# A change to a kernel

A Trainium2 kernel in raw Bass for eight cores. Each change is traced through the code before it is run; then its result is given, and at the end why.

## The reference

~~~python
import math
import jax, jax.numpy as jnp
from jax import lax
import numpy as np
D_MODEL = 1024
BATCH = 32
SEQ = 2048
DEPTH = 1
MIX_WIDTH = D_MODEL
POOL_WIDTH = MIX_WIDTH // 2
POOL_WINDOWS = (2, 4, 8, 16)
POOL_GROUPS = len(POOL_WINDOWS)
POOL_CH = POOL_WIDTH // POOL_GROUPS
SGU_WIDTH = MIX_WIDTH - POOL_WIDTH
SGU_HEADS = 4
SGU_HD = SGU_WIDTH // SGU_HEADS
CHUNK = 128
IN_COLS = POOL_WIDTH + 2 * SGU_WIDTH
D_FF = int(math.ceil((8 * D_MODEL / 3) / 256) * 256)
LN_EPS = 1e-5
DEEPNORM_ALPHA = float((2.0 * DEPTH) ** 0.25)
DEEPNORM_BETA = float((8.0 * DEPTH) ** -0.25)
kernel_name = "hybrid_pool_sgu_deepnorm_layer"
def layer_norm(x, g, b):
    xf = x.astype(jnp.float32)
    mu = jnp.mean(xf, axis=-1, keepdims=True)
    var = jnp.mean(jnp.square(xf - mu), axis=-1, keepdims=True)
    out = (xf - mu) * lax.rsqrt(var + LN_EPS)
    return (out * g.astype(jnp.float32) + b.astype(jnp.float32)).astype(x.dtype)
def causal_multiscale_pool(xp):
    S = xp.shape[1]
    xf = xp.astype(jnp.float32)
    cs0 = jnp.pad(jnp.cumsum(xf, axis=1), ((0, 0), (1, 0), (0, 0)))
    pos = jnp.arange(1, S + 1, dtype=jnp.int32)
    outs = []
    for g, w in enumerate(POOL_WINDOWS):
        sl = slice(g * POOL_CH, (g + 1) * POOL_CH)
        c = cs0[..., sl]
        lower = jnp.pad(c, ((0, 0), (w - 1, 0), (0, 0)))[:, :S]
        cnt = jnp.minimum(pos, w).astype(jnp.float32)[None, :, None]
        outs.append((c[:, 1:] - lower) / cnt - xf[..., sl])
    return jnp.stack(outs, axis=2)
def spatial_gating(z, ln_g, ln_b, w_s, b_s):
    B, S, _ = z.shape
    u, v = z[..., :SGU_WIDTH], z[..., SGU_WIDTH:]
    v = layer_norm(v, ln_g, ln_b)
    v = v.reshape(B, S // CHUNK, CHUNK, SGU_HEADS, SGU_HD)
    mask = jnp.tril(jnp.ones((CHUNK, CHUNK), dtype=w_s.dtype))
    ws = w_s * mask[None]
    mixed = jnp.einsum('hts,bnshd->bnthd', ws, v)
    mixed = mixed + jnp.transpose(b_s)[None, None, :, :, None]
    return u * mixed.reshape(B, S, SGU_WIDTH)
def swiglu_ffn(h, w_gate_up, w_down):
    gu = jnp.einsum('bsd,df->bsf', h, w_gate_up)
    gate, up = gu[..., :D_FF], gu[..., D_FF:]
    return jnp.einsum('bsf,fd->bsd', jax.nn.silu(gate) * up, w_down)
def setup_inputs(seed: int = 0) -> dict:
    key = jax.random.key(seed)
    ks = jax.random.split(key, 16)
    f32 = jnp.float32
    def nrm(k, shape, scale):
        return jax.random.normal(k, shape, f32) * scale
    return {
        "x": jax.random.normal(ks[0], (BATCH, SEQ, D_MODEL), f32),
        "w_in": nrm(ks[1], (DEPTH, D_MODEL, IN_COLS), D_MODEL ** -0.5),
        "pool_w": nrm(ks[2], (DEPTH, POOL_GROUPS, POOL_CH, POOL_CH), POOL_CH ** -0.5),
        "pool_scale": 1.0 + nrm(ks[3], (DEPTH, POOL_WIDTH), 0.1),
        "sgu_ln_g": 1.0 + nrm(ks[4], (DEPTH, SGU_WIDTH), 0.01),
        "sgu_ln_b": nrm(ks[5], (DEPTH, SGU_WIDTH), 0.01),
        "sgu_w": nrm(ks[6], (DEPTH, SGU_HEADS, CHUNK, CHUNK), CHUNK ** -0.5),
        "sgu_b": 1.0 + nrm(ks[7], (DEPTH, SGU_HEADS, CHUNK), 0.01),
        "w_out": nrm(ks[8], (DEPTH, MIX_WIDTH, D_MODEL), MIX_WIDTH ** -0.5 * DEEPNORM_BETA),
        "ln1_g": 1.0 + nrm(ks[9], (DEPTH, D_MODEL), 0.01),
        "ln1_b": nrm(ks[10], (DEPTH, D_MODEL), 0.01),
        "w_gate_up": nrm(ks[11], (DEPTH, D_MODEL, 2 * D_FF), D_MODEL ** -0.5),
        "w_down": nrm(ks[12], (DEPTH, D_FF, D_MODEL), D_FF ** -0.5 * DEEPNORM_BETA),
        "ln2_g": 1.0 + nrm(ks[13], (DEPTH, D_MODEL), 0.01),
        "ln2_b": nrm(ks[14], (DEPTH, D_MODEL), 0.01),
    }
def reference(x, w_in, pool_w, pool_scale, sgu_ln_g, sgu_ln_b, sgu_w, sgu_b,
              w_out, ln1_g, ln1_b, w_gate_up, w_down, ln2_g, ln2_b):
    B, S, _ = x.shape
    alpha = jnp.asarray(DEEPNORM_ALPHA, dtype=x.dtype)
    for l in range(DEPTH):
        proj = jnp.einsum('bsd,dc->bsc', x, w_in[l])
        xp = proj[..., :POOL_WIDTH]
        zg = jax.nn.gelu(proj[..., POOL_WIDTH:], approximate=False)
        pooled = causal_multiscale_pool(xp)
        pool_out = jnp.einsum('bsgc,gcd->bsgd', pooled, pool_w[l].astype(jnp.float32))
        pool_out = (pool_out.reshape(B, S, POOL_WIDTH) * pool_scale[l]).astype(x.dtype)
        sgu_out = spatial_gating(zg, sgu_ln_g[l], sgu_ln_b[l], sgu_w[l], sgu_b[l])
        mix = jnp.concatenate([pool_out, sgu_out], axis=-1)
        mix = jnp.einsum('bsc,cd->bsd', mix, w_out[l])
        h = layer_norm(alpha * x + mix, ln1_g[l], ln1_b[l])
        x = layer_norm(alpha * h + swiglu_ffn(h, w_gate_up[l], w_down[l]), ln2_g[l], ln2_b[l])
    return x
~~~

## The kernel

This version passes the check below. Parts that the changes do not touch are left out, as marked.

~~~python
import numpy as np
from contextlib import ExitStack
import concourse.bass as bass
import concourse.mybir as mybir
from concourse.bass_utils import run_bass_kernel_spmd
F32 = mybir.dt.float32
F16 = mybir.dt.float16
AF = mybir.ActivationFunctionType
ALU = mybir.AluOpType
N_CORES = 8
D = 1024
SEQ = 2048
TOK = 4 * SEQ
T = 1024
NT = TOK // T
DFF = 2816
NJ = DFF // 128
NH = NJ // 2
ALPHA = float(2.0 ** 0.25)
EPS = 1e-5
# ... lines 21 to 23 left out
def span(region, lo, hi):
    return [(region, i) for i in range(lo // GRAN, (hi + GRAN - 1) // GRAN)]
class Sched:
# ... lines 27 to 31 left out
        self.eng, self.fn, self.dur, self.kind, self.nbytes = [], [], [], [], []
        self.deps = []
        self.last_write = {}
        self.reads = {}
# ... lines 36 to 65 left out
    def task(self, eng, fn, reads=(), writes=(), excl=(), dur=0.2):
        return self._add(eng, fn, list(reads) + list(excl), list(writes) + list(excl), dur, "op", 0)
    def dma(self, q, out, in_, reads=(), writes=(), nbytes=524288, is_out=False):
        def fn(e):
            return e.dma_start(out=out, in_=in_)
        t = self._add(q, fn, list(reads), list(writes), 0.1 if q == "sp" else 1.0, "dma", nbytes)
        if is_out:
            self.out_dmas.append(t)
        return t
# ... lines 75 to 78 left out
    def schedule(self):
# ... lines 80 to 90 left out
        due = [0.0] * n
# ... lines 92 to 110 left out
        while count < n:
# ... lines 112 to 144 left out
            for u in users[t]:
                left[u] -= 1
                lat = self.LAT if (self.eng[u] != e or self.kind[t] == "dma") else 0.05
                ready[u] = max(ready[u], fin + lat)
# ... lines 149 to 154 stand in the diff
    def build(self, eng_sems, dma_sems):
        pos = {}
# ... lines 157 to 174 left out
        for e in self.ENGS:
            waited = {}
            prog = []
            for t in self.order[e]:
# ... lines 179 to 188 left out
                if self.kind[t] == "dma" and sem_last[t][1] > 0:
# ... lines 190 to 193 left out
                for k, (sem, val) in best.items():
                    waited[k] = val
                    prog.append(("wait", sem, val))
                prog.append(("op", self.fn[t], pos[t][0], 1 if self.kind[t] == "op" else 16))
            self.prog[e] = prog
        last = {}
        for t in self.out_dmas:
            sem, val = pos[t]
            if id(sem) not in last or last[id(sem)][1] < val:
                last[id(sem)] = (sem, val)
        for sem, val in last.values():
            self.prog["sp"].append(("wait", sem, val))
# ... lines 206 to 211 left out
def build_nc():
    nc = bass.Bass("TRN2", target_bir_lowering=False)
    def din(name, shape):
        return nc.dram_tensor(name, list(shape), F32, kind="ExternalInput").ap()
# ... lines 216 to 225 left out
    w_outp_d = din("w_outp", [128, 4, D])
# ... lines 227 to 233 left out
    w_gu_d = din("w_gate_up", [NJ, 128, 2048])
# ... lines 235 to 237 left out
    out_d = nc.dram_tensor("out", [TOK, D], F32, kind="ExternalOutput").ap()
    scr_gu = nc.dram_tensor("scr_gu", [NJ, 128, 3584], F16, kind="Internal").ap()
    scr_dn = nc.dram_tensor("scr_dn", [7, 128, NH * 512], F16, kind="Internal").ap()
    scr_in = nc.dram_tensor("scr_in", [6, 128, 2048], F16, kind="Internal").ap()
    scr_out = nc.dram_tensor("scr_out", [4, 128, 2048], F16, kind="Internal").ap()
    with ExitStack() as es:
        def sb(name, shape, dt):
            return es.enter_context(nc.sbuf_tensor("sb_" + name, list(shape), dt))
        aR = sb("a", [128, 2 * NJ * 512], F16)
        hT = sb("hT", [128, 7 * 2048], F16)
        H = sb("h", [128, 12, D], F32)
        M = sb("mix", [128, 8, T], F16)
        XS = sb("xs", [128, 8192], F16)
        ring = sb("ring", [128, 7 * 2048], F16)
        g1B = sb("g1B", [128, D], F32)
        b1B = sb("b1B", [128, D], F32)
        g2B = sb("g2B", [128, D], F32)
        b2B = sb("b2B", [128, D], F32)
        Bsg = sb("Bsg", [128, 4, 128], F32)
        wsT = sb("wsT", [128, 4, 128], F16)
        ident = sb("ident", [128, 128], F16)
        g1T = sb("g1T", [128, 8], F32)
        b1T = sb("b1T", [128, 8], F32)
        sgT = sb("sgT", [128, 4], F32)
        scaleT = sb("scaleT", [128, 4], F32)
# ... lines 263 to 269 stand in the diff
        ps = es.enter_context(nc.psum_tensor("ps", [128, 8, 512], F32))
        eng_sems = {e: es.enter_context(nc.semaphore("sem_" + e)) for e in Sched.ENGS}
        dma_sems = {"sp": [es.enter_context(nc.semaphore(f"dsem_sp{i}")) for i in range(24)],
                    "pool": [es.enter_context(nc.semaphore(f"dsem_pool{i}")) for i in range(12)]}
        S = Sched()
        def fv(region, byte_lo, n):
            return region[:, byte_lo // 2: byte_lo // 2 + 2 * n].bitcast(F32)
        def hv(region, byte_lo, n):
            return region[:, byte_lo // 2: byte_lo // 2 + n]
        def bk(b):
            return [("ps", b)]
        def D1(n):
            return 0.15 + n / 960.0
        def D2(n):
            return 0.07 + n / 1920.0
        def A1(n, ptr=0, acc=0):
            return 0.18 + n / 1200.0 + 0.093 * ptr + 0.1 * acc
        def mm(items, bank_i, rd, ncol=512, wr=()):
            def f(t):
                for o, l, r, s0, s1 in items:
                    ins = t.matmul(o, lhsT=l, rhs=r, start=s0, stop=s1, skip_group_check=True)
                return ins
            S.task("pe", f, reads=rd, writes=wr, excl=bk(bank_i), dur=len(items) * (0.216 if ncol == 512 else 0.056))
        def tt(out, in0, in1, op, rd, wr, dur, excl=(), eng="dve"):
            S.task(eng, lambda v: v.tensor_tensor(out=out, in0=in0, in1=in1, op=op),
                   reads=rd, writes=wr, excl=excl, dur=dur)
        def stt(out, in0, scalar, in1, op0, op1, rd, wr, dur, excl=(), accum=None):
            def f(v):
                if accum is None:
                    return v.scalar_tensor_tensor(out=out, in0=in0, scalar=scalar, in1=in1, op0=op0, op1=op1)
                return v.scalar_tensor_tensor(out=out, in0=in0, scalar=scalar, in1=in1, op0=op0, op1=op1,
                                              accum_out=accum)
            S.task("dve", f, reads=rd, writes=wr, excl=excl, dur=dur + (0.1 if accum is not None else 0))
        def ts(out, in0, s1, s2, op0, op1, rd, wr, dur, eng="dve", excl=()):
            S.task(eng, lambda v: v.tensor_scalar(out=out, in0=in0, scalar1=s1, scalar2=s2, op0=op0, op1=op1),
                   reads=rd, writes=wr, dur=dur, excl=excl)
        def act(out, in_, func, rd, wr, dur, excl=(), bias=None, scale=None, accum=None):
            def f(a):
                kw = {}
                if bias is not None:
                    kw["bias"] = bias
                if scale is not None:
                    kw["scale"] = scale
                if accum is not None:
                    kw["accum_out"] = accum
                return a.activation(out=out, in_=in_, func=func, **kw)
            S.task("act", f, reads=rd, writes=wr, excl=excl, dur=dur)
        def load(dst, src, name, q="sp", nbytes=None, rd=()):
            S.dma(q, dst, src, reads=rd, writes=name, nbytes=nbytes or 65536)
        XW = 16384
        KX = [span("xs", 0, XW)]
        def x_keys(half):
            return [("xs", i) for k in range(8)
                    for i in range((k * 2048 + half * 1024) // GRAN, (k * 2048 + half * 1024 + 1024) // GRAN)]
        Xv = XS[:, :].rearrange("p (k t) -> p k t", k=8)
        def load_x(mt):
            if mt >= NT:
# ... lines 327 to 333 stand in the diff
            ring_n[0] += 1
            return s
        def rk(s, lo=0, hi=4096):
            return span("ring", s * 4096 + lo, s * 4096 + hi)
        def rw(s, lo=0, hi=2048):
            return ring[:, s * 2048 + lo: s * 2048 + hi]
        def chunk_load(src, n, key, cast=False):
            s = ring_slot()
            S.dma("pool" if cast else "sp", rw(s, 0, n), src, reads=[] if cast else key if type(key) is list else [key],
                  writes=rk(s, 0, 2 * n), nbytes=256 * n * (2 if cast else 1))
            return s
        def row_slot(mt, b):
            if b >= 4:
                return b
            return b if mt % 2 == 0 else 8 + b
        def hk(s, dh=None):
            if dh is None:
                return span("h", s * 4096, s * 4096 + 4096)
            return span("h", s * 4096 + dh * 2048, s * 4096 + dh * 2048 + 2048)
        def load_rows(mt, b):
            s = row_slot(mt, b)
# ... lines 355 to 368 stand in the diff
            stt(H[:, s, :], H[:, s, :], st[:, row, 5:6], bB[:], ALU.mult, ALU.add,
                hk(s) + [("st", row, 5), bk_], hk(s), 1.28)
        A_HALF = NJ * 1024
        def ak(lo, hi):
# ... lines 373 to 389 stand in the diff
            return span("mix", k * 2048 + lo * 2, k * 2048 + hi * 2)
        HB = {"B11": 0, "B21": 1, "B22": 2, "T1": 3, "T2": 4, "T3": 5, "T4": 6}
# ... lines 392 to 398 left out
        def bank():
            b = bank_i[0] % 8
            bank_i[0] += 1
            return b
# ... lines 403 to 405 left out
        def fetch_in(mt, c):
            if mt == 0:
                in_chunks[c] = chunk_load(w_in_d[c], 2048, None, cast=True)
            elif mt == 1:
                s = in_chunks[c]
                S.dma("sp", scr_in[c], rw(s), reads=rk(s, 0, 4096) + [("ev", 0, 20 + 2 * c)], writes=[("scr_in", c)])
                return s
            else:
                return chunk_load(scr_in[c], 2048, ("scr_in", c))
            return in_chunks[c]
        def setup_early():
            load(ident[:], ident_d, ["ident"], q="pool")
            load(sgT[:], sgT_d, ["sgT"], nbytes=2048)
            load(scaleT[:], scaleT_d, ["scaleT"], nbytes=2048)
            load(cw[:], cw_d, ["cw"], nbytes=32768)
            load(g1T[:], g1T_d, ["g1T"], nbytes=4096)
            load(b1T[:], b1T_d, ["b1T"], nbytes=4096)
            load(fv(hT, 0, 512).rearrange("p (h t) -> p h t", h=4), sguwT_d, span("hT", 0, 2048), nbytes=262144)
            load(fv(hT, 2048, 512).rearrange("p (h t) -> p h t", h=4), maskT_d, span("hT", 2048, 4096), nbytes=262144)
            load(hv(hT, 4096, 512), sbB_d, span("hT", 4096, 5120), q="pool", nbytes=262144)
            load(fv(hT, 5120, 512).rearrange("p (h t) -> p h t", h=4), bsB_d, span("hT", 5120, 7168), nbytes=262144)
            load(fv(hT, 7168, 512).rearrange("p (g c) -> p g c", g=4), poolwT_d, span("hT", 7168, 9216), nbytes=262144)
            load(hv(hT, 10240, 4096).rearrange("p (g c) -> p g c", g=4), w_outp_d, span("hT", 10240, 18432), q="pool",
                 nbytes=2 << 20)
            Hs = H[:, 8:10, :].rearrange("p a c -> p (a c)").bitcast(F16).rearrange("p (d h c) -> p d h c", d=2, h=4)
            load(Hs, w_outs_d, hk(8) + hk(9), q="pool", nbytes=2 << 20)
            tt(wsT[:].rearrange("p h t -> p (h t)"), fv(hT, 0, 512), fv(hT, 2048, 512), ALU.mult,
               span("hT", 0, 4096), ["wsT"], D1(512))
# ... lines 434 to 437 left out
        def setup_late():
            load(g1B[:], g1B_d, ["g1B"], nbytes=524288, rd=[("ev", 1, 1)])
            load(b1B[:], b1B_d, ["b1B"], nbytes=524288, rd=[("ev", 1, 1)])
            load(g2B[:], g2B_d, ["g2B"], nbytes=524288, rd=[("ev", 1, 1)])
            load(b2B[:], b2B_d, ["b2B"], nbytes=524288, rd=[("ev", 1, 1)])
        def fold_v(dh):
            return hv(hT, 18432 + dh * 4096, 2048), span("hT", 18432 + dh * 4096, 22528 + dh * 4096)
        def Hs_v(dh):
            v = H[:, 8:10, :].rearrange("p a c -> p (a c)").bitcast(F16)
            return v[:, dh * 2048:(dh + 1) * 2048], span("h", 8 * 4096 + dh * 4096, 8 * 4096 + dh * 4096 + 4096)
        def setup_pe():
            b = bank()
            mm([(ps[:, b, h * 128:(h + 1) * 128], hv(hT, 4096, 512)[:, h * 128:(h + 1) * 128], wsT[:, h, :], True, True)
                for h in range(4)], b, span("hT", 4096, 5120) + ["wsT"], 128)
            tt(Bsg[:].rearrange("p h t -> p (h t)"), ps[:, b, :], fv(hT, 5120, 512), ALU.add,
               span("hT", 5120, 7168), ["Bsg"], D1(512), excl=bk(b))
            fold = hv(hT, 18432, 4096).rearrange("p (d g c) -> p d g c", d=2, g=4)
            for dh in range(2):
                for g in range(4):
                    b = bank()
                    mm([(ps[:, b, :], hv(hT, 9216, 512)[:, g * 128:(g + 1) * 128],
                         hv(hT, 10240, 4096)[:, g * 1024 + dh * 512: g * 1024 + dh * 512 + 512], True, True)], b,
                       span("hT", 9216, 18432))
                    o = 18432 + dh * 4096 + g * 1024
                    act(fold[:, dh, g, :], ps[:, b, :], AF.Copy, [], span("hT", o, o + 1024), A1(512), excl=bk(b))
        def in_stage(mt, prev):
            odd = mt % 2
            def vmm(b, sl):
                bi = bank()
# ... lines 467 to 494 stand in the diff
                mv = M[:, 4 + h, half * 512:half * 512 + 512]
                mkk = mk(4 + h, half * 512, half * 512 + 512)
                uo = U_O + h * 2048 + half * 1024
                stt(mv.rearrange("p (q t) -> p q t", q=4), ps[:, bi, :].rearrange("p (q t) -> p q t", q=4),
                    sgT[:, h:h + 1], Bsg[:, h:h + 1, :].broadcast_to([128, 4, 128]), ALU.mult, ALU.add,
                    ["Bsg", "sgT"], mkk, D1(512), excl=bk(bi))
                tt(mv, mv, uv[:, h, half * 512:half * 512 + 512], ALU.mult, mkk + ak(uo, uo + 1024), mkk, D2(512))
            sl = [fetch_in(mt, 0), fetch_in(mt, 1)]
            for b in range(8):
                vmm(b, sl)
# ... lines 505 to 523 stand in the diff
                for half in range(2):
                    bi = cmm(g, half, s)
                    act(xp[:, g, 16 + half * 512:16 + half * 512 + 512], ps[:, bi, :], AF.Copy, [],
                        xpk(g, 16 + half * 512, 16 + half * 512 + 512), A1(512), excl=bk(bi))
                if odd:
                    S.task("pool", lambda e, g=g: e.tensor_copy(out=xp[:, g, 0:16], in_=halo[:, g, :]),
                           reads=[("halo", g)], writes=xpk(g, 0, 16), dur=0.3)
# ... lines 531 to 537 left out
                S.task("dve", lambda v, g=g, w=w, init=init: v.tensor_tensor_scan(
                    out=yv, data0=xp[:, g, 16:1040], data1=xp[:, g, 16 - w:1040 - w], initial=init,
                    op0=ALU.add, op1=ALU.subtract),
                    reads=xpk(g, 0, 1040) + ([("ylast", g)] if odd else []), writes=yk, dur=2.2)
                if not odd:
                    S.task("dve", lambda v, g=g: v.tensor_copy(out=ylast[:, g:g + 1], in_=yv[:, T - 1:T]),
                           reads=yk, writes=[("ylast", g)], dur=0.1)
# ... lines 545 to 562 stand in the diff
            if half == 1:
                for a, b in ((0, 2), (2, 4)):
                    d = D2(1024)
# ... lines 566 to 573 left out
        def out_stage(mt):
# ... lines 575 to 595 left out
            if mt == 0:
                for i in range(4):
                    v = (fold_v, Hs_v)[i % 2](i // 2)
# ... lines 599 to 645 stand in the diff
                w = ring[:, gw(s, blk): gw(s, blk) + 512].rearrange("p (k f) -> p k f", k=4)
                h = hTv(bn_).rearrange("p (k t) -> p k t", k=4)
                mm([(ps[:, bi, :], w[:, k, :], h[:, k, :], first and k == 0, k == 3) for k in range(4)], bi,
# ... lines 649 to 651 left out
            def P(name, j):
# ... lines 653 to 678 left out
                elif name == 3:
                    prod(j, 6, "B22", xb, False)
                    act(l2, ps[:, xb, :], AF.Silu, [], sk(l2o, 1024), A1(512), excl=bk(xb))
                    tt(a2, a2, l2, ALU.mult, a2k + sk(l2o, 1024), a2k, D2(512))
                elif name == 4:
# ... lines 684 to 696 stand in the diff
            def o(x):
                return x + f0 * 1024
            tt(hv(dreg, o(dst_o), n), hv(aR, o(a_o[1]), n) if a_o[0] == "a" else hv(hT, o(a_o[1]), n), hv(aR, o(b_o), n),
               op, span(a_o[0], o(a_o[1]), o(a_o[1]) + 2 * n) + ak(o(b_o), o(b_o) + 2 * n),
               span(dname, o(dst_o), o(dst_o) + 2 * n), D2(n))
        A11, A12, A21, A22 = a_off(0, 0), a_off(0, NH), a_off(1, 0), a_off(1, NH)
        E1 = 12288
        KSPLIT = ((0, 2), (2, 4), (4, 6), (6, 8), (8, 10), (10, 11))
        XB = (5, 6, 7, 4)
        YB = (0, 1, 2, 3)
        def dn_row_stt(b, mt, dh, bi, first, final):
            s = row_slot(mt, b)
            row = 16 + b
            hh = H[:, s, dh * 512:(dh + 1) * 512]
# ... lines 711 to 780 stand in the diff
            for dh in range(2):
                for k0, k1 in ((0, 2), (2, 4), (4, 6), (6, 8), (8, 10), (10, 11)):
# ... lines 783 to 789 left out
                    for b in range(8):
                        bi = banks[b]
                        items, rd = [], []
                        for k, x in fs:
                            f = k + NH * (x if dh == 0 else 1 - x)
                            o = a_off(b // 4, f) + (b % 4) * 256
# ... lines 796 to 807 stand in the diff
                reg = H[:, s0:s0 + 2, :].rearrange("p a c -> p (a c)").bitcast(F16)
                base = s0 * 4096
# ... lines 810 to 820 left out
                for p_, i in ((0, 0), (1, 1), (2, 2), (5, 3), (3, 4), (4, 5), (6, 6)):
                    S.dma("sp", scr_dn[p_, :, k * 512:(k + 1) * 512], v(i), reads=kk(i),
                          writes=[("scr_dnp", p_, k)], nbytes=131072)
        def drain(g):
# ... lines 825 to 838 stand in the diff
            drain(dn)
            if mt + 1 < NT:
# ... lines 841 to 850 stand in the diff
                    dn_prep(0)
        S.schedule()
        S.build(eng_sems, dma_sems)
# ... lines 854 to 886 left out
def kernel(x, w_in, pool_w, pool_scale, sgu_ln_g, sgu_ln_b, sgu_w, sgu_b,
# ... lines 888 to 894 left out
    wu = wi[:, :, 512:1024].reshape(8, 128, 2, 256).transpose(2, 1, 0, 3).reshape(2, 128, 2048)
    wp = wi[:, :, 0:512].reshape(8, 128, 2, 256).transpose(2, 1, 0, 3).reshape(2, 128, 2048)
# ... lines 897 to 903 stand in the diff
        "w_in": f(np.concatenate([wv, wu, wp], axis=0)),
        "pool_wT": f(f(pool_w)[0].transpose(2, 0, 1)),
        "scaleT": f(f(pool_scale)[0].reshape(4, 128).T),
# ... lines 907 to 923 left out
        in_maps.append(dict(shared, x=xc, xT=xT))
# ... lines 925 to 929 left out
~~~

## The check

Each version is built for the chip and then run in the instruction-level simulator with its race detector on. The run must end, and the outputs must be finite and agree with the reference within bounds. A version can fail by a data race, a semaphore race, a deadlock, NaN or inf, wrong values, a read of memory that it has not written, or a refusal by the build. The simulator fills memory that was never written with NaN and refuses most reads of bytes that still belong to an earlier tile.

## Change 1, to the kernel above

~~~diff
--- before.py
+++ after.py
@@ -149,6 +149,7 @@
                 if left[u] == 0 and self.eng[u] != "pe":
                     avail[self.eng[u]].add(u)
         self.order = order
+        self.due = due
         self.done = done
         self.makespan = max(done)
         self.ideal_end = clock
@@ -263,7 +264,7 @@
         cw = sb("cw", [128, 4, 16], F32)
         halo = sb("halo", [128, 4, 16], F16)
         ylast = sb("ylast", [128, 4], F32)
-        nhalf = sb("nhalf", [128, 1], F32)
+        nhalf = sb("nhalf", [128, 8], F32)
         st = sb("st", [128, 24, 8], F32)
         stv = sb("stv", [128, 8, 12], F32)
         junk = sb("junk", [128, D], F16)
@@ -327,7 +328,7 @@
                 return
             for half in range(2):
                 S.dma("pool", Xv[:, :, half * 512:(half + 1) * 512], xT_d[mt, :, :, half * 512:(half + 1) * 512],
-                      writes=x_keys(half), nbytes=2 << 20)
+                      reads=[("evd", mt - 2, 2 + 2 * half)], writes=x_keys(half), nbytes=2 << 20)
         ring_n = [1]
         def ring_slot():
             s = ring_n[0] % NRING
@@ -355,14 +356,22 @@
             r0 = mt * T + b * 128
             S.dma("sp", H[:, s, :], x_d[r0:r0 + 128, :], reads=[("ev", 0, 8 + b)] if mt == 0 else [],
                   writes=hk(s), nbytes=524288)
-        def ln_stats(row, s, out16, out16_keys):
-            nm, ssq, ve, rs = (st[:, row, c:c + 1] for c in (2, 3, 4, 5))
+        def ln_square(row, s):
+            nm, ssq = st[:, row, 2:3], st[:, row, 3:4]
             ts(nm, st[:, row, 0:1], st[:, row, 1:2], -1.0 / D, ALU.add, ALU.mult,
                [("st", row, 0), ("st", row, 1)], [("st", row, 2)], 0.12)
-            act(out16, H[:, s, :], AF.Square, hk(s) + [("st", row, 2)], out16_keys + [("st", row, 3)],
-                A1(D, 1, 1), bias=nm, accum=ssq)
-            ts(ve, ssq, 1.0 / D, EPS, ALU.mult, ALU.add, [("st", row, 3)], [("st", row, 4)], 0.3, eng="pool")
-            tt(rs, ve, nhalf[:, 0:1], ALU.pow, [("st", row, 4), "nhalf"], [("st", row, 5)], 0.8, eng="pool")
+            act(junk[:], H[:, s, :], AF.Square, hk(s) + [("st", row, 2)], ["junk", ("st", row, 3)],
+                A1(D, 1, 1) + 0.1, bias=nm, accum=ssq)
+        def ln_rstd(r0, n, z):
+            def col(c):
+                return st[:, r0:r0 + n, c:c + 1]
+            def ck(c):
+                return [("st", r, c) for r in range(r0, r0 + n)]
+            ts(col(4), col(3), 1.0 / D, EPS, ALU.mult, ALU.add, ck(3), ck(4), 0.5, eng="pool")
+            tt(col(5), col(4), nhalf[:, 0:n].rearrange("p (n o) -> p n o", o=1), ALU.pow, ck(4) + ["nhalf"], ck(5), 0.95,
+               eng="pool")
+            if z:
+                tt(col(6), col(2), col(5), ALU.mult, ck(2) + ck(5), ck(6), 0.5, eng="pool")
         def ln_affine(row, s, gB, bB, gk, bk_):
             stt(H[:, s, :], H[:, s, :], st[:, row, 2:3], gB[:], ALU.add, ALU.mult,
                 hk(s) + [("st", row, 2), gk], hk(s), 1.27)
@@ -373,17 +382,18 @@
             return span("a", lo, hi)
         def a_off(half, f):
             return half * A_HALF + f * 1024
-        XP_O, XP_W = 14208, 1040
-        Y_O = 10112
+        XP_O, XP_W = 12288, 1280
+        Y_O = 8192
         U_O = A_HALF + 14336
         Z_O = A_HALF + 6144
-        Z16_O = 0
-        GV_O = A_HALF
         xp = hv(aR, XP_O, 4 * XP_W).rearrange("p (g t) -> p g t", g=4)
         yv = fv(aR, Y_O, T)
         uv = hv(aR, U_O, 4 * T).rearrange("p (h t) -> p h t", h=4)
         zv = hv(aR, Z_O, 8 * 512).rearrange("p (b c) -> p b c", b=8)
-        z16 = hv(aR, Z16_O, 4 * D).rearrange("p (b c) -> p b c", b=4)
+        z16_at = [("a", i * 2048) for i in range(4)] + [("hT", 24576), ("hT", 26624), ("a", A_HALF), ("a", A_HALF + 2048)]
+        def z16(b):
+            r, o = z16_at[b]
+            return hv(aR if r == "a" else hT, o, D), span(r, o, o + 2048)
         def xpk(g, lo, hi):
             return ak(XP_O + g * XP_W * 2 + lo * 2, XP_O + g * XP_W * 2 + hi * 2)
         def mk(k, lo, hi):
@@ -467,28 +477,35 @@
                 mm([(ps[:, bi, :], Xv[:, k, b * 128:(b + 1) * 128],
                      rw(sl[k // 4], (k % 4) * 512, (k % 4) * 512 + 512), k == 0, k == 7) for k in range(8)], bi,
                    x_keys(b // 4) + rk(sl[0], 0, 4096) + rk(sl[1], 0, 4096), wr=[("ev", mt, b)])
-                go = GV_O + (b % 2) * 2048
-                gv = fv(aR, go, 512)
-                act(gv, ps[:, bi, :], AF.Gelu, [], ak(go, go + 2048), A1(512), excl=bk(bi))
-                S.task("dve", lambda v: v.bn_stats(out=stv[:, b, 0:6], in_=gv), reads=ak(go, go + 2048),
+                go = 12288 + (b % 4) * 2048
+                gv = fv(hT, go, 512)
+                gk = span("hT", go, go + 2048)
+                act(gv, ps[:, bi, :], AF.Gelu, [], gk, A1(512), excl=bk(bi))
+                S.task("dve", lambda v: v.bn_stats(out=stv[:, b, 0:6], in_=gv), reads=gk,
                        writes=[("stv", b, 0)], dur=D1(512))
                 S.task("dve", lambda v: v.bn_aggr(out=stv[:, b, 6:8], in_=stv[:, b, 0:6]), reads=[("stv", b, 0)],
                        writes=[("stv", b, 1)], dur=0.2)
-                ts(stv[:, b, 8:9], stv[:, b, 7:8], 1.0, EPS, ALU.mult, ALU.add, [("stv", b, 1)], [("stv", b, 2)], 0.3,
-                   eng="pool")
-                tt(stv[:, b, 9:10], stv[:, b, 8:9], nhalf[:, 0:1], ALU.pow, [("stv", b, 2), "nhalf"],
-                   [("stv", b, 3)], 0.8, eng="pool")
-                zo = Z_O + b * 1024
-                ts(zv[:, b, :], gv, stv[:, b, 6:7], stv[:, b, 9:10], ALU.subtract, ALU.mult,
-                   ak(go, go + 2048) + [("stv", b, 1), ("stv", b, 3)], ak(zo, zo + 1024), D2(512))
+                if b % 2 == 1:
+                    p0 = b - 1
+                    def col(c):
+                        return stv[:, p0:p0 + 2, c:c + 1]
+                    def ck(c):
+                        return [("stv", p0, c), ("stv", p0 + 1, c)]
+                    ts(col(8), col(7), 1.0, EPS, ALU.mult, ALU.add, ck(1), ck(2), 0.5, eng="pool")
+                    tt(col(9), col(8), nhalf[:, 0:2].rearrange("p (n o) -> p n o", o=1), ALU.pow, ck(2) + ["nhalf"],
+                       ck(3), 0.95, eng="pool")
+                    for x in (p0, b):
+                        go = 12288 + (x % 4) * 2048
+                        zo = Z_O + x * 1024
+                        ts(zv[:, x, :], fv(hT, go, 512), stv[:, x, 6:7], stv[:, x, 9:10], ALU.subtract, ALU.mult,
+                           span("hT", go, go + 2048) + [("stv", x, 1), ("stv", x, 3)], ak(zo, zo + 1024), 0.42)
             def cmm(c, half, s):
                 bi = bank()
                 w = rw(s).rearrange("p (k c) -> p k c", k=8)
                 mm([(ps[:, bi, :], w[:, k, (c % 2) * 128:(c % 2) * 128 + 128], Xv[:, k, half * 512:half * 512 + 512],
                      k == 0, k == 7) for k in range(8)], bi, x_keys(half) + rk(s, 0, 4096), wr=[("ev", mt, 8 + 2 * (c % 4) + half)] if c < 4 else ())
                 return bi
-            def sgu(h, half):
-                bi = bank()
+            def sgu(h, half, bi):
                 mm([(ps[:, bi, q * 128:(q + 1) * 128], zv[:, half * 4 + q, h * 128:(h + 1) * 128], wsT[:, h, :],
                      True, True) for q in range(4)], bi,
                    ak(Z_O + half * 4096, Z_O + half * 4096 + 4096) + ["wsT"], 128)
@@ -505,19 +522,7 @@
             if mt == 0:
                 setup_pe()
             if prev is not None:
-                ln1_z(prev, 0)
-                transposes(prev, 0)
-                ln1_z(prev, 1)
-            for c in range(4):
-                if c % 2 == 0:
-                    s = fetch_in(mt, 2 + c // 2)
-                for half in range(2):
-                    bi = cmm(c, half, s)
-                    uo = U_O + c * 2048 + half * 1024
-                    act(uv[:, c, half * 512:half * 512 + 512], ps[:, bi, :], AF.Gelu, [], ak(uo, uo + 1024), A1(512),
-                        excl=bk(bi))
-            if prev is not None:
-                transposes(prev, 1)
+                ln1_z(prev)
             for g in range(4):
                 if g % 2 == 0:
                     s = fetch_in(mt, 4 + g // 2)
@@ -545,18 +550,29 @@
                     tt(yv[:, 0:16], yv[:, 0:16], cw[:, g, :], ALU.mult, yk + ["cw"], yk, 0.12)
                 stt(M[:, g, :], xp[:, g, 16:1040], -float(w), yv, ALU.mult, ALU.add, yk + xpk(g, 16, 1040),
                     mk(g, 0, T), D1(T))
-            for half in range(2):
-                for h in range(4):
-                    sgu(h, half)
+            if prev is not None:
+                transposes(prev, 0)
+            for c in range(4):
+                if c == 3 and prev is not None:
+                    transposes(prev, 1)
+                if c % 2 == 0:
+                    s = fetch_in(mt, 2 + c // 2)
+                for half in range(2):
+                    bi = cmm(c, half, s)
+                    uo = U_O + c * 2048 + half * 1024
+                    act(uv[:, c, half * 512:half * 512 + 512], ps[:, bi, :], AF.Gelu, [], ak(uo, uo + 1024), A1(512),
+                        excl=bk(bi))
+            return [lambda b, h=h, half=half: sgu(h, half, b) for half in range(2) for h in range(4)]
         def transposes(mt, half):
-            for k in range(8):
+            for k in (0, 4, 1, 5, 2, 6, 3, 7):
                 bi = bank()
                 pv = ps[:, bi, :].bitcast(F16)
-                def f(t, k=k, pv=pv):
+                zs = [z16(half * 4 + q) for q in range(4)]
+                def f(t, k=k, pv=pv, zs=zs):
                     for q in range(4):
-                        ins = t.transpose(pv[:, q * 128:(q + 1) * 128], z16[:, q, k * 128:(k + 1) * 128], ident[:])
+                        ins = t.transpose(pv[:, q * 128:(q + 1) * 128], zs[q][0][:, k * 128:(k + 1) * 128], ident[:])
                     return ins
-                S.task("pe", f, reads=ak(Z16_O, Z16_O + 8192) + ["ident"], excl=bk(bi), dur=4 * 0.056)
+                S.task("pe", f, reads=[x for z in zs for x in z[1]] + ["ident"], excl=bk(bi), dur=4 * 0.056)
                 n = ("B11", "T3")[half] if k < 4 else ("B21", "B22")[half]
                 act(hTv(n, k % 4, k % 4 + 1), pv[:, 0:512], AF.Identity, ["g1T", "b1T"], hTk(n, k % 4, k % 4 + 1),
                     A1(512, 2), excl=bk(bi), scale=g1T[:, k:k + 1], bias=b1T[:, k:k + 1])
@@ -599,47 +615,54 @@
                     S.dma("sp", scr_out[i], v[0], reads=v[1] + [("ev", 0, 16 + i)], writes=[("scr_out", i)])
             ln1_stats(mt)
         def ln1_stats(mt):
+            for half in range(2):
+                for b in range(half * 4, half * 4 + 4):
+                    ln_square((mt % 2) * 8 + b, row_slot(mt, b))
+                ln_rstd((mt % 2) * 8 + half * 4, 4, True)
+        def ln1_z(mt):
             for b in range(8):
-                row = (mt % 2) * 8 + b
-                ln_stats(row, row_slot(mt, b), junk[:], ["junk"])
-                tt(st[:, row, 6:7], st[:, row, 2:3], st[:, row, 5:6], ALU.mult, [("st", row, 2), ("st", row, 5)],
-                   [("st", row, 6)], 0.3, eng="pool")
-        def ln1_z(mt, half):
-            for b in range(half * 4, half * 4 + 4):
                 s = row_slot(mt, b)
                 row = (mt % 2) * 8 + b
-                zo = Z16_O + (b % 4) * 2048
-                act(z16[:, b % 4, :], H[:, s, :], AF.Identity, hk(s) + [("st", row, 5), ("st", row, 6)],
-                    ak(zo, zo + 2048), A1(D, 2), scale=st[:, row, 5:6], bias=st[:, row, 6:7])
+                z, zk = z16(b)
+                act(z, H[:, s, :], AF.Identity, hk(s) + [("st", row, 5), ("st", row, 6)], zk,
+                    A1(D, 2), scale=st[:, row, 5:6], bias=st[:, row, 6:7])
         def ln1_affines(mt):
             for b in range(8):
                 ln_affine((mt % 2) * 8 + b, row_slot(mt, b), g1B, b1B, "g1B", "b1B")
         S1O, S2O, S4O, SL1O, SL2O = 0, 4096, 8192, 12288, 14336
-        def gu_products(mt):
+        def gu_products(mt, sgus):
             info = {}
             def gw(s, i):
                 return s * 3584 + i * 512
             def start(j):
                 s = j % 4
-                if mt == 0:
-                    blk = [ring[:, gw(s, i): gw(s, i) + 512] for i in range(7)]
-                    def bkk(i, n=1):
-                        return span("ring", 2 * gw(s, i), 2 * gw(s, i) + n * 1024)
-                    for i, c in ((0, 0), (4, 1024)):
-                        S.dma("pool", ring[:, gw(s, i): gw(s, i) + 1024], w_gu_d[j, :, c:c + 1024],
-                              writes=bkk(i, 2), nbytes=1 << 19)
-                    d = D2(512)
-                    tt(blk[3], blk[4], blk[5], ALU.add, bkk(4) + bkk(5), bkk(3), d)
-                    tt(blk[4], blk[0], blk[4], ALU.subtract, bkk(0) + bkk(4), bkk(4), d)
-                    tt(blk[2], blk[3], blk[0], ALU.subtract, bkk(3) + bkk(0), bkk(2), d)
-                    tt(blk[6], blk[1], blk[2], ALU.subtract, bkk(1) + bkk(2), bkk(6), d)
-                    S.dma("sp", scr_gu[j], ring[:, gw(s, 0): gw(s, 0) + 3584], reads=bkk(0, 7),
-                          writes=[("scr_gu", j)], nbytes=917504)
+                def bkk(i, n=1):
+                    return span("ring", 2 * gw(s, i), 2 * gw(s, i) + n * 1024)
+                def bl(i, n=1):
+                    return ring[:, gw(s, i): gw(s, i) + n * 512]
+                def gk(*ii):
+                    return [("scr_gu", j, i) for i in ii]
+                if mt <= 1:
+                    for i, c in ((0, 0), (5, 1024)):
+                        if mt == 0:
+                            S.dma("pool", bl(i, 2), w_gu_d[j, :, c:c + 1024], writes=bkk(i, 2), nbytes=1 << 19)
+                            S.dma("sp", scr_gu[j, :, i * 512:(i + 2) * 512], bl(i, 2), reads=bkk(i, 2),
+                                  writes=gk(i, i + 1), nbytes=1 << 18)
+                        else:
+                            S.dma("sp", bl(i, 2), scr_gu[j, :, i * 512:(i + 2) * 512], reads=gk(i, i + 1),
+                                  writes=bkk(i, 2), nbytes=1 << 18)
+                    d = 0.42
+                    tt(bl(3), bl(6), bl(5), ALU.add, bkk(5, 2), bkk(3), d)
+                    tt(bl(4), bl(0), bl(6), ALU.subtract, bkk(0) + bkk(6), bkk(4), d)
+                    tt(bl(2), bl(3), bl(0), ALU.subtract, bkk(3) + bkk(0), bkk(2), d)
+                    tt(bl(6), bl(1), bl(2), ALU.subtract, bkk(1, 2), bkk(6), d)
+                    if mt == 1:
+                        S.dma("sp", scr_gu[j, :, 1024:2560], bl(2, 3), reads=bkk(2, 3), writes=gk(2, 3, 4), nbytes=393216)
+                        S.dma("sp", scr_gu[j, :, 3072:3584], bl(6), reads=bkk(6), writes=gk(6), nbytes=131072)
                 else:
                     for i, n in ((0, 3), (3, 4)):
-                        S.dma("sp", ring[:, gw(s, i): gw(s, i) + n * 512], scr_gu[j, :, i * 512:(i + n) * 512],
-                              reads=[("scr_gu", j)], writes=span("ring", 2 * gw(s, i), 2 * gw(s, i) + n * 1024),
-                              nbytes=n * 131072)
+                        S.dma("sp", bl(i, n), scr_gu[j, :, i * 512:(i + n) * 512], reads=gk(*range(i, i + n)),
+                              writes=bkk(i, n), nbytes=n * 131072)
                 info[j] = s
             def prod(j, blk, bn_, bi, first):
                 s = info[j]
@@ -684,13 +707,19 @@
                     prod(j, 5, "T4", yb, False)
                     tt(a1, ps[:, yb, :], s2, ALU.add, sk(s2o, 2048), a1k, D1(512), excl=bk(yb))
                     tt(a1, a1, l1, ALU.mult, a1k + sk(l1o, 1024), a1k, D2(512))
-            for c in range(NJ + 1):
+            head = ((1, 0), (2, 0), (1, 1), (2, 1), (6, 0), (6, 1), (5, 0), (7, 0), (1, 2), (3, 0), (2, 2), (4, 0),
+                    (5, 1), (7, 1), (6, 2), (3, 1), (4, 1))
+            for name, j in head:
+                P(name, j)
+            for c in range(3, NJ + 1):
                 for name, dj in ((1, 0), (5, 1), (2, 0), (7, 1), (6, 0), (3, 1), (4, 1)):
                     j = c - dj
                     if 0 <= j < NJ:
                         P(name, j)
                         if c == NJ:
                             yield
+                    if name in (2, 3) and sgus:
+                        sgus.pop(0)(5 + len(sgus) % 3)
         def asum(dst_o, dst_r, a_o, b_o, op, f0, f1):
             n = (f1 - f0) * 512
             dreg, dname = dst_r
@@ -711,70 +740,77 @@
             stt(hh, hh, ALPHA if first else 1.0, ps[:, bi, :], ALU.mult, ALU.add, hk(s, dh),
                 hk(s, dh) + ([("st", row, dh)] if final else []), D1(512), excl=bk(bi),
                 accum=st[:, row, dh:dh + 1] if final else None)
-        def ln2(mt, b):
-            s = row_slot(mt, b)
-            row = 16 + b
-            ln_stats(row, s, junk[:], ["junk"])
-            ln_affine(row, s, g2B, b2B, "g2B", "b2B")
-            r0 = mt * T + b * 128
-            S.dma("sp", out_d[r0:r0 + 128, :], H[:, s, :], reads=hk(s), nbytes=524288, is_out=True)
+        def ln2(mt, bs, batch):
+            for b in bs:
+                ln_square(16 + b, row_slot(mt, b))
+            for b in range(bs[0], bs[-1] + 1, batch):
+                ln_rstd(16 + b, batch, False)
+            for b in bs:
+                s = row_slot(mt, b)
+                ln_affine(16 + b, s, g2B, b2B, "g2B", "b2B")
+                r0 = mt * T + b * 128
+                S.dma("sp", out_d[r0:r0 + 128, :], H[:, s, :], reads=hk(s), nbytes=524288, is_out=True)
         def dn_strassen(mt):
             ring_n[0] = 4
+            seen = []
             def phase(prod, reg, base, banks, first):
                 regv, regn = reg
-                for c, (k0, k1) in enumerate(((0, 4), (4, 8), (8, 11))):
-                    s = chunk_load(scr_dn[prod, :, k0 * 512:k1 * 512], (k1 - k0) * 512,
-                                   [("scr_dnp", prod, k) for k in range(k0, k1)])
-                    for i in range(4):
-                        bi = banks[i]
-                        mm([(ps[:, bi, :], hv(regv, base + k * 1024 + i * 256, 128),
-                             rw(s, (k - k0) * 512, (k - k0 + 1) * 512), first and k == 0, k == NH - 1)
-                            for k in range(k0, k1)], bi,
-                           [x for k in range(k0, k1) for x in span(regn, base + k * 1024 + i * 256,
-                                                                   base + k * 1024 + i * 256 + 256)]
-                           + rk(s, 0, (k1 - k0) * 1024))
-                        yield c, i
-            for c, i in phase(0, (aR, "a"), A11, XB, True):
-                if c == 2:
+                ss = [chunk_load(scr_dn[prod, :, k0 * 512:k1 * 512], (k1 - k0) * 512,
+                                 [("scr_dnp", prod, k) for k in range(k0, k1)]) for k0, k1 in ((0, 4), (4, 8), (8, 11))]
+                parts = [(k0, k1, i) for k0, k1 in ((0, 4), (4, 8), (8, 11)) for i in range(4)] if prod == 0 \
+                    else [(0, NH, i) for i in range(4)]
+                for k0, k1, i in parts:
+                    bi = banks[i]
+                    mm([(ps[:, bi, :], hv(regv, base + k * 1024 + i * 256, 128),
+                         rw(ss[k // 4], (k % 4) * 512, (k % 4 + 1) * 512), first and k == 0, k == NH - 1)
+                        for k in range(k0, k1)], bi,
+                       [x for k in range(k0, k1)
+                        for x in span(regn, base + k * 1024 + i * 256, base + k * 1024 + i * 256 + 256)]
+                       + [x for c in range(k0 // 4, (k1 + 3) // 4) for x in rk(ss[c])],
+                       wr=[("evd", mt, len(seen))] if i == 0 and k0 == 0 else ())
+                    yield i, k1 == NH
+                seen.append(prod)
+            summed = False
+            for i, last in phase(0, (aR, "a"), A11, XB, True):
+                if last:
                     dn_row_stt(i, mt, 0, XB[i], True, False)
                 yield
-                if c == 0 and i == 3:
+                if i == 3 and not last and not summed:
+                    summed = True
                     for f0, f1 in KSPLIT:
                         asum(E1, (hT, "hT"), ("a", A21), A22, ALU.add, f0, f1)
                     for f0, f1 in KSPLIT:
                         asum(A21, (aR, "a"), ("a", A11), A21, ALU.subtract, f0, f1)
             for f0, f1 in KSPLIT:
                 asum(A11, (aR, "a"), ("hT", E1), A11, ALU.subtract, f0, f1)
-            for c, i in phase(1, (aR, "a"), A12, YB, True):
-                if c == 2:
+            for i, last in phase(1, (aR, "a"), A12, YB, True):
+                if last:
                     dn_row_stt(i, mt, 0, YB[i], False, True)
                 yield
             for f0, f1 in KSPLIT:
                 asum(A12, (aR, "a"), ("a", A12), A11, ALU.subtract, f0, f1)
-            for c, i in phase(4, (aR, "a"), A11, XB, False):
-                if c == 2:
+            for i, last in phase(4, (aR, "a"), A11, XB, False):
+                if last:
                     dn_row_stt(4 + i, mt, 0, XB[i], True, False)
                 yield
-            for c, i in phase(5, (aR, "a"), A21, YB, True):
-                if c == 2:
+            for i, last in phase(5, (aR, "a"), A21, YB, True):
+                if last:
                     dn_row_stt(4 + i, mt, 1, YB[i], True, False)
                 yield
-            for c, i in phase(3, (hT, "hT"), E1, XB, False):
-                if c == 2:
+            for i, last in phase(3, (hT, "hT"), E1, XB, False):
+                if last:
                     dn_row_stt(4 + i, mt, 1, XB[i], False, True)
                 yield
-            for c, i in phase(6, (aR, "a"), A22, YB, False):
-                if c == 2:
+            for i, last in phase(6, (aR, "a"), A22, YB, False):
+                if last:
                     dn_row_stt(4 + i, mt, 0, YB[i], False, True)
                 yield
-            for i in range(4):
-                ln2(mt, 4 + i)
-            for c, i in phase(2, (aR, "a"), A12, XB, False):
-                if c == 2:
+            ln2(mt, range(4, 8), 4)
+            for i, last in phase(2, (aR, "a"), A12, XB, False):
+                if last:
                     dn_row_stt(i, mt, 1, XB[i], True, True)
                 yield
-            for i in range(4):
-                ln2(mt, i)
+            ln2(mt, range(4), 1 if mt == NT - 1 else 4)
         def dn_plain(mt):
             ring_n[0] = 4
             banks = (5, 6, 7, 4, 0, 1, 2, 3)
@@ -796,12 +832,12 @@
                             items.append((ps[:, bi, :], hv(aR, o, 128), rv[:, k - k0, x, :], k == 0 and x == 0,
                                           k == NH - 1 and x == 1))
                             rd += ak(o, o + 256)
-                        mm(items, bi, rd + rk(s, 0, 2 * n))
+                        mm(items, bi, rd + rk(s, 0, 2 * n), wr=[("evd", mt, (dh * 6 + k0 // 2) // 2)] if b == 0 else ())
                         if k1 == NH:
                             dn_row_stt(b, mt, dh, bi, True, True)
                         yield
-            for b in (4, 5, 6, 7, 0, 1, 2, 3):
-                ln2(mt, b)
+            ln2(mt, range(4, 8), 4)
+            ln2(mt, range(4), 4)
         def dn_prep(spare):
             for k in range(NH):
                 s0 = spare * 4 + (k % 2) * 2
@@ -825,14 +861,15 @@
             for _ in g:
                 pass
         setup_early()
-        in_stage(0, None)
+        for i, f in enumerate(in_stage(0, None)):
+            f(bank())
         out_stage(0)
         load_x(1)
-        in_stage(1, 0)
+        sgus = in_stage(1, 0)
         setup_late()
         ln1_affines(0)
         for mt in range(NT):
-            gu = gu_products(mt)
+            gu = gu_products(mt, sgus)
             dn = dn_plain(mt) if mt == 0 else dn_strassen(mt)
             for _ in gu:
                 next(dn)
@@ -841,10 +878,10 @@
                 out_stage(mt + 1)
                 if mt + 2 < NT:
                     load_x(mt + 2)
-                    in_stage(mt + 2, mt + 1)
+                    sgus = in_stage(mt + 2, mt + 1)
                 else:
+                    ln1_z(mt + 1)
                     for half in range(2):
-                        ln1_z(mt + 1, half)
                         transposes(mt + 1, half)
                 ln1_affines(mt + 1)
                 if mt == 0:
@@ -897,7 +934,7 @@
     wo = f(w_out)[0]
     wg = f(w_gate_up)[0].reshape(2, 4, 128, 2, NJ, 128)
     wg = wg.transpose(4, 2, 3, 0, 1, 5)
-    wg = np.stack([wg[:, :, 0, 0], wg[:, :, 0, 1], wg[:, :, 1, 0], wg[:, :, 1, 1]], axis=2)
+    wg = np.stack([wg[:, :, 0, 0], wg[:, :, 0, 1], wg[:, :, 1, 1], wg[:, :, 1, 0]], axis=2)
     wd = f(w_down)[0].reshape(2, NH, 128, 2, 512).transpose(1, 2, 0, 3, 4)
     wd = np.stack([wd[:, :, 0, 0], wd[:, :, 1, 0], wd[:, :, 1, 1], wd[:, :, 0, 1]], axis=2)
     shared = {
~~~

### Trace

1. Hunks in order.
 - `self.due = due` is bookkeeping only.
 - `nhalf` widens from [128,1] to [128,8].
 - `load_x` gains a read key `("evd", mt - 2, 2 + 2 * half)`.
 - `ln_stats` is split into `ln_square` and a batched `ln_rstd` on the pool engine, over `st`.
 - The layout of `aR` moves: XP_O 12288, XP_W 1280, Y_O 8192. `z16` becomes eight pieces in `aR` and `hT`.
 - `vmm` moves `gv` from `aR` to `hT`, at 12288 + (b % 4) * 2048, and batches the rstd in pairs. `sgu` takes a bank argument.
 - In `in_stage` the pool part precedes the u part, and the sgu calls are returned as closures.
 - `transposes` and `ln1_z` follow the new `z16`.
 - `gu_products` changes the weight blocks, the scratch traffic and the head order, and runs the sgus with banks 5 to 7.
 - `ln2` is batched. Strassen phases load three chunks at once and write `evd` keys.
 - The main loop passes `sgus`. The host swaps two gate/up blocks.

2. Layout of `aR`, which has 2 × 22528 bytes with A_HALF = 22528. `xp` needs 4 × 1280 × 2 = 10240 bytes, so it covers 12288 to 22528 and ends exactly at A_HALF. `yv` covers 8192 to 12288, and the first four z16 pieces cover 0 to 8192. The upper half holds z16 at +0 to +4096, zv at +6144 to +14336, and uv at +14336 to +22528, which is the end. There is no overlap. The scan reads up to column 1040 of 1280. In `hT`, 7 × 2048 fp16 is 28672 bytes, and the two z16 pieces cover 24576 to 28672. This layout fits.

3. `load_x`: does the key name a writer? For `load_x(1)` it is `("evd", -1, 2)`, which no printed line writes, so it adds no order. For `load_x(2)`, called after `drain(dn)`, dn_plain(0) has written indices `(dh * 6 + k0 // 2) // 2`, which run 0 to 5, so 2 and 4 exist. In the Strassen path `len(seen)` runs 0 to 6. The key only delays the load, and it points back to earlier tasks, so no cycle arises.

4. `nhalf` with eight columns: its fill is in a part left out, so whether it covers all columns cannot be read here. The slices `nhalf[:, 0:n]` use n of 1, 2 or 4. `col(c)` and the rearranged `nhalf` have the same shape, [128, n, 1], and all operands are in SBUF, which the pool engine may access. In `ln1_stats` the rows are (mt % 2) * 8 + half * 4, four of them, and each `ln_square` writes its columns 2 and 3 before the `ln_rstd` that reads column 3.

5. Now `gv` in `hT`. The four slots are bytes 12288–14336, 14336–16384, 16384–18432 and 18432–20480. Who else holds those bytes on the first tile? `setup_early` runs first and has `load(hv(hT, 10240, 4096)..., w_outp_d, span("hT", 10240, 18432), q="pool", ...)`. Three of the four slots therefore lie on w_outp.

6. Who reads w_outp, and when? `setup_pe` multiplies with `hv(hT, 10240, 4096)[:, g * 1024 + dh * 512: ...]`, under the keys `span("hT", 9216, 18432)`. In `in_stage(0, None)` the order is `sl = [fetch_in(mt, 0), fetch_in(mt, 1)]`, then `for b in range(8): vmm(b, sl)`, and only then `if mt == 0: setup_pe()`. The change leaves that order alone. Before it, `gv` was at GV_O = A_HALF in `aR`, so w_outp survived until setup_pe.

7. By hand. At b = 0, `act(gv, ps[:, bi, :], AF.Gelu, [], gk, ...)` writes hT 12288–14336 after the load. At b = 1 it writes 14336–16384, at b = 2 16384–18432, at b = 3 18432–20480. b = 4 to 7 write the same four slots again. Then setup_pe reads g = 0 at 10240–12288 (intact), g = 1 at 12288–14336, g = 2 at 14336–16384 and g = 3 at 16384–18432, the last three holding the fp32 Gelu results of b = 4, 5 and 6.

8. Could the scheduler move the fold matmuls ahead of the Gelu writes? The keys say the opposite: the matmuls read spans whose last writers, in task order, are those activations. They are ordered after the Gelu writes, and the writes are ordered after the load by the same keys. So there is no race to report, just the wrong contents on every schedule. Moving the load later is not possible either, since it is the earlier writer.

9. What does the matmul see? fp32 Gelu results read as fp16. The high half of each word has an fp16 exponent field of 31 only for huge floats, so it is finite. The low half is mantissa bits of an fp32 accumulation and a table evaluation. Such bits are close to arbitrary, and about one in 32 has exponent field 31, meaning inf or NaN. Each output column contracts 128 partitions, so nearly every odd column meets one: 1 − (31/32)^128 is about 0.98.

10. The path onward: `act(fold[:, dh, g, :], ps[...], AF.Copy, ...)` puts those columns into `fold` for g = 1 to 3. `fold_v` and the DMA to `scr_out` carry the folded output weights. The mix for every row then includes NaN columns, and the layer norm spreads a NaN over its whole row. Fold slot 0 at hT 18432 is written after the gv slot 3 readers by key, so that overlap does no further damage.

11. The weight blocks: the host now stores w11 and w10 at blocks 5 and 6. `bl(3)` = bl(6) + bl(5) and `bl(4)` = bl(0) − bl(6) match the old blk[4] + blk[5] and blk[0] − blk[4]. bl(6) is rewritten last. For mt = 1 the raw blocks come back under keys 0, 1, 5, 6, and then 2, 3, 4 and 6 are stored. This is consistent.

12. Deferred sgus: two pops per c from c = 3, eight in all by c = 6. Half 0 reads zv at A_HALF+6144, which is row f = 6 of the upper half, and is done by c = 4. Half 1 starts at f = 10. uv starts at f = 14, and product j stays at or below 6 until then. Whether banks 5 to 7 are free of open product groups at each pop depends on lines left out.

13. Weighing: the overwritten w_outp is certain on every schedule and is met in the setup of the first tile. It is ordered by the declared keys, so neither a race nor a deadlock is expected from it. The fp32-as-fp16 bit patterns make NaN or inf far more likely than merely finite wrong values. The forecast is non-finite values, first in the folded weights and then in the output.

Verdict before the run: it produces NaN or inf (chance of passing: 4 in 100).

### Result

The version produced NaN or inf.

~~~text
NonfiniteError: sb_hT has 1065 nan elements, 1.62506103515625%
~~~

## Trying a fix

Steps 5 to 9 found this fault. The 1065 NaNs in `sb_hT`, at 1.62506103515625%, imply 65536 elements: one [128, 512] fp16 operand of a fold matmul, about one low half-word in 32 being NaN. The first tile's `gv` needs storage outside staged w_outp; bytes 0 to 8192 of `aR` provide it, whereas running `setup_pe` first would expose `fold` to slot 3.

~~~diff
--- before.py
+++ after.py
@@ -478,7 +478,9 @@
                      rw(sl[k // 4], (k % 4) * 512, (k % 4) * 512 + 512), k == 0, k == 7) for k in range(8)], bi,
                    x_keys(b // 4) + rk(sl[0], 0, 4096) + rk(sl[1], 0, 4096), wr=[("ev", mt, b)])
-                go = 12288 + (b % 4) * 2048
-                gv = fv(hT, go, 512)
-                gk = span("hT", go, go + 2048)
+                def gv_at(x):
+                    reg, name, base = (aR, "a", 0) if mt == 0 else (hT, "hT", 12288)
+                    go = base + (x % 4) * 2048
+                    return fv(reg, go, 512), span(name, go, go + 2048)
+                gv, gk = gv_at(b)
                 act(gv, ps[:, bi, :], AF.Gelu, [], gk, A1(512), excl=bk(bi))
                 S.task("dve", lambda v: v.bn_stats(out=stv[:, b, 0:6], in_=gv), reads=gk,
@@ -496,8 +498,8 @@
                        ck(3), 0.95, eng="pool")
                     for x in (p0, b):
-                        go = 12288 + (x % 4) * 2048
+                        gx, gxk = gv_at(x)
                         zo = Z_O + x * 1024
-                        ts(zv[:, x, :], fv(hT, go, 512), stv[:, x, 6:7], stv[:, x, 9:10], ALU.subtract, ALU.mult,
-                           span("hT", go, go + 2048) + [("stv", x, 1), ("stv", x, 3)], ak(zo, zo + 1024), 0.42)
+                        ts(zv[:, x, :], gx, stv[:, x, 6:7], stv[:, x, 9:10], ALU.subtract, ALU.mult,
+                           gxk + [("stv", x, 1), ("stv", x, 3)], ak(zo, zo + 1024), 0.42)
             def cmm(c, half, s):
                 bi = bank()
~~~

On tile 0 no z16 piece is live, so bytes 0 to 8192 of `aR` hold four Gelu slots below `yv` at 8192, and w_outp reaches `setup_pe` intact. Later tiles use `hT` after the fold and its copies have been read. No new space is needed, and views and keys move together. What could still surface is the left-out fill of the widened `nhalf`, or a deferred sgu using a bank with an open product group. A pass is likely. Chance of passing: 80 in 100.

The patched version gave wrong values.

~~~text
output 0 (32, 2048, 1024): relative error 5.742e-02 (under 2e-2 is asked for); farthest at (8, 44, 736): 0.16371020674705505 for -0.44892871379852295
~~~

### A second try, on top of the first

The first fault is gone: the output is finite, and another fault shows. The error is 5.742e-02 against 2e-2, farthest at (8, 44, 736), in a tile's first token half. The new `head` runs (1, 2) before (3, 0), and (2, 2) before (4, 0). The old order ran (3, 0) and (4, 0) before (1, 2). P(4, j) multiplies `a1` by `l1`; `SL1O` to `SL2O` is 2048 bytes, two 1024-byte slots. Likely P(2, 2) refills the slot that P(4, 0) still needs: l1's producer and slot choice are left out. Whether the bank `xb`, continued by P(3, 0), is at risk from P(1, 2) too rests on left-out lines. Keys keep this wrong order, so no race shows. A repair must finish product 0 before product 2 starts; reordering `head` supplies that without more scratch.

~~~diff
--- before.py
+++ after.py
@@ -710,6 +710,6 @@
                     tt(a1, ps[:, yb, :], s2, ALU.add, sk(s2o, 2048), a1k, D1(512), excl=bk(yb))
                     tt(a1, a1, l1, ALU.mult, a1k + sk(l1o, 1024), a1k, D2(512))
-            head = ((1, 0), (2, 0), (1, 1), (2, 1), (6, 0), (6, 1), (5, 0), (7, 0), (1, 2), (3, 0), (2, 2), (4, 0),
-                    (5, 1), (7, 1), (6, 2), (3, 1), (4, 1))
+            head = ((1, 0), (2, 0), (1, 1), (2, 1), (6, 0), (6, 1), (5, 0), (7, 0), (3, 0), (4, 0), (1, 2), (5, 1),
+                    (2, 2), (7, 1), (6, 2), (3, 1), (4, 1))
             for name, j in head:
                 P(name, j)
~~~

Product 0 now ends before product 2 begins, so two alternating slots suffice; the early work on products 0 and 1 stays, and from (1, 2) on the old order is kept. All 17 entries remain, each product in its old internal order. The small error fits damage to few of the 22 blocks. Left are a single buffer shared by products 0 and 1, or a deferred sgu in a bank with an open group, both resting on left-out lines. Chance of passing: 72 in 100.

The patched version passed the check.

The passing run confirms both edits together: `gv` keeps off w_outp, and product 0 ends before product 2 starts (not run on a chip). The `l1` and `xb` readings guess at left-out lines, and P(4, j) also reads `yb` and `s2`. "must finish product 0 before product 2 starts" is too strong: if that guess is right, (4, 0) before (2, 2) would do for `l1`, and (3, 0) before (1, 2) for `xb`. Given up are the first tile's `gv` place and product 2's early start.

## Why change 1 failed

Bytes loaded early must not be rewritten before their last reader; the rule comes from the code. Before the change `GV_O = A_HALF` kept `gv` in `aR`, away from the weights that `setup_pe()` reads after all eight `vmm` calls. A chip would be harmed too: the code overwrites the weights whatever checks it (not run there).

The NaN hid a second fault, in `head`. Its rule also comes from the code: where products take turns in a fixed number of slots, the next product to use a slot may write it only after the last reader of the one before. The old loop kept this by running `(3, 1)` and `(4, 1)` in turn c, so product j was finished before product j + 2 began. The new list ran (1, 2) before (3, 0) and (2, 2) before (4, 0), and at least one of these was too soon. The keys order such accesses as the program writes them, so only the values show it. Which slot or bank was hit, and that products two apart share it, rests on left-out lines.

The trace in hindsight. The forecast of the first result was right, and steps 5 to 7 decided it; step 8 rests on the left-out dependency lines. Step 9: "nearly every odd column meets one" is false counted from 0: the low half is the first fp16 of each word, so the even columns. Step 13: "first in the folded weights" is false: the share of 1.6% fits the fp16 operand read from hT, while folded output would be NaN in about half its columns. Step 1 lists the new head order, but no step compares it with the old one, and there the second fault lay. The doubts of steps 4 and 12 are settled in the simulator: the patched version passed with the fill of `nhalf` and the deferred sgus' banks and places untouched.

To carry over. When a change moves a scratch buffer into a shared region, list every tensor that lives there, those loaded during setup included, and check that in task order no new write falls between a write of it and the last read of what that write stored. When it reorders pipelined steps, check the same for every reused slot. Key-based ordering orders such an overlap but does not keep the contents.
